# A change to a kernel

A Trainium2 kernel in Tile. Each change is traced through the code before it is run; then its result is given, and at the end why.

## The inputs

From the reference program:

~~~python
D_MODEL = 1024
BATCH = 1
SEQ = 1024
DEPTH = 2
POOL_WINDOWS = (2, 4, 8, 16)
POOL_GROUP = D_MODEL // 8
POOL_WIDTH = POOL_GROUP * len(POOL_WINDOWS)
SSM_D_INNER = D_MODEL
SSM_HEAD_DIM = 64
SSM_HEADS = SSM_D_INNER // SSM_HEAD_DIM
SSM_GROUPS = 2
SSM_STATE = 128
SSM_CONV = 4
SSM_CHUNK = 128
SSM_CONV_DIM = SSM_D_INNER + 2 * SSM_GROUPS * SSM_STATE
EVEN_IN = POOL_WIDTH + SSM_D_INNER + SSM_CONV_DIM + SSM_HEADS
EVEN_MIX = POOL_WIDTH + SSM_D_INNER
FOX_HEADS = 8
FOX_HEAD_DIM = 64
FOX_WIDTH = FOX_HEADS * FOX_HEAD_DIM
MLA_HEADS = 8
MLA_NOPE = 64
MLA_ROPE = 32
MLA_V = 64
MLA_Q_RANK = 512
MLA_KV_RANK = 256
ROPE_THETA = 10000.0
ODD_IN = 3 * FOX_WIDTH + FOX_HEADS + MLA_Q_RANK + MLA_KV_RANK + MLA_ROPE
ODD_MIX = FOX_WIDTH + MLA_HEADS * MLA_V
ATTN_BLOCK = 128
D_FF = -(-8 * D_MODEL // (3 * 256)) * 256
DEEPNORM_ALPHA = (2 * DEPTH) ** 0.25
DEEPNORM_BETA = (8 * DEPTH) ** -0.25
N_EVEN = (DEPTH + 1) // 2
N_ODD = DEPTH // 2
LN_EPS = 1e-5
RMS_EPS = 1e-6
~~~

The reference program's inputs, by name, type and shape:

~~~text
x: float32 [1, 1024, 1024]
even_w_in: float32 [1, 1024, 3088]
pool_w: float32 [1, 4, 128, 128]
pool_scale: float32 [1, 512]
conv_w: float32 [1, 4, 1536]
conv_b: float32 [1, 1536]
dt_bias: float32 [1, 16]
a_log: float32 [1, 16]
d_skip: float32 [1, 16]
ssm_norm_w: float32 [1, 1024]
even_w_out: float32 [1, 1536, 1024]
odd_w_in: float32 [1, 1024, 2344]
fgate_b: float32 [1, 8]
q_norm_w: float32 [1, 512]
w_uq: float32 [1, 512, 768]
kv_norm_w: float32 [1, 256]
w_ukv: float32 [1, 256, 1024]
odd_w_out: float32 [1, 1024, 1024]
ffn_w_gate: float32 [2, 1024, 2816]
ffn_w_up: float32 [2, 1024, 2816]
ffn_w_down: float32 [2, 2816, 1024]
ln_mix_g: float32 [2, 1024]
ln_mix_b: float32 [2, 1024]
ln_ffn_g: float32 [2, 1024]
ln_ffn_b: float32 [2, 1024]
~~~

## The kernel

This version passes the check below. Parts that the changes do not touch are left out, as marked.

~~~python
import math
from contextlib import ExitStack
import numpy as np
import concourse.bass as bass
import concourse.tile as tile
from concourse import mybir
from concourse._compat import with_exitstack
F32 = mybir.dt.float32
F32R = mybir.dt.float32r
BF16 = mybir.dt.bfloat16
AF = mybir.ActivationFunctionType
ALU = mybir.AluOpType
AX = mybir.AxisListType
PSUM = bass.MemoryType.PSUM
P = 128
T = 1024
D = 1024
KT = D // P
NT = T // P
D_FF = 2816
NFF = D_FF // P
POOL_WINDOWS = (2, 4, 8, 16)
ALPHA = 4.0 ** 0.25
LN_EPS = 1e-5
RMS_EPS = 1e-6
BIG_NEG = -3.0e38
NCH = T // P
V_CONVW, V_CONVB, V_NORMW, V_DSKIP, V_PSCALE, V_QN, V_KVN, V_DTB, V_FGB, V_ALOG, V_LN, V_N = (
    0, 48, 60, 68, 76, 80, 84, 86, 87, 88, 104, 152)
C_ID, C_TRI, C_TMASK, C_SEL, C_CNT, C_N = 0, 128, 256, 384, 416, 480
def run_all(gen):
    for _ in gen:
        pass
def weave(chain, fill, done):
    live = True
    def pull():
        nonlocal live
        if live:
            try:
                next(fill)
            except StopIteration:
                live = False
    for want in chain:
        if isinstance(want, str):
            while want not in done:
                assert live, want
                pull()
        else:
            for _ in range(want):
                pull()
    while live:
        pull()
class Trunk:
    def __init__(self, ctx, tc, ap):
        self.tc = tc
        self.nc = tc.nc
        self.ap = ap
        self.big = ctx.enter_context(tc.tile_pool(name="big", bufs=47))
        self.cst = ctx.enter_context(tc.tile_pool(name="cst", bufs=1))
        self.sm = ctx.enter_context(tc.tile_pool(name="sm", bufs=4))
        self.pp = ctx.enter_context(tc.tile_pool(name="pp", bufs=1, space=PSUM))
        self.uid = 0
        self.ahead = 1
        self.tail = 4
        self.dma_ahead = 2
        self.w_fox = (1, 1, 2, 2)
        self.lag_fox, self.lag_mla = 1, 1
        self.w_lat = (4, 4, 5, 5)
        self.w_mla = (1, 1, 1, 1)
        self.constants()
    def nm(self, s):
        self.uid += 1
        return f"{s}_{self.uid}"
    def slot(self, shape=(P, 1024), dt=F32, name="b"):
        return self.big.tile(list(shape), dt, tag="big", name=self.nm(name))
    def ps(self, tag, bufs):
        return self.pp.tile([P, 1024 if tag == "pa" else 512], F32, tag=tag, name=self.nm(tag), bufs=bufs)
    def pa(self):
        return self.ps("pa", 2)
    def pb(self):
        return self.ps("pb", 2)
    def pc(self, w):
        return self.ps(("pv", "pf")[w % 2], 1)
    def small(self, shape, tag, dt=F32, bufs=4):
        return self.sm.tile(list(shape), dt, tag=tag, name=self.nm(tag), bufs=bufs)
    def constants(self):
        nc, c = self.nc, self.cst
        self.con = c.tile([P, C_N], F32, name="con")
        nc.sync.dma_start(out=self.con, in_=self.ap["consts"])
        self.vec = c.tile([P, V_N], F32, name="vec")
        nc.scalar.dma_start(out=self.vec, in_=self.ap["vecs"])
        self.ident = self.con[:, C_ID:C_ID + P]
        self.tri = self.con[:, C_TRI:C_TRI + P]
        self.cnt = self.con[:, C_CNT:C_CNT + 64]
        self.idb = c.tile([P, P], BF16, name="idb")
        nc.vector.tensor_copy(out=self.idb, in_=self.ident)
        self.mskb = c.tile([P, P], BF16, name="mskb")
        nc.vector.tensor_scalar(out=self.mskb, in0=self.con[:, C_TMASK:C_TMASK + P],
                                scalar1=BIG_NEG, scalar2=None, op0=ALU.mult)
        self.zerob = c.tile([P, P], BF16, name="zerob")
        nc.vector.memset(self.zerob, 0.0)
        self.ones = c.tile([P, P], F32, name="ones")
        nc.vector.memset(self.ones, 1.0)
        self.sel = c.tile([P, 24], F32R, name="sel")
        nc.vector.tensor_copy(out=self.sel, in_=self.con[:, C_SEL:C_SEL + 24])
    def hi(self, out, in_, scale=None):
        if scale is None:
            self.nc.scalar.copy(out=out, in_=in_)
        else:
            self.nc.scalar.activation(out=out, in_=in_, func=AF.Copy if isinstance(scale, float) else AF.Identity,
                                      scale=scale)
    def lo(self, out, in_, hi, scale=None, eng=None):
        eng = eng or self.nc.vector
        if scale is None:
            eng.tensor_tensor(out=out, in0=in_, in1=hi.bitcast(F32), op=ALU.subtract)
        else:
            eng.scalar_tensor_tensor(out=out, in0=in_, scalar=scale, in1=hi.bitcast(F32),
                                     op0=ALU.mult, op1=ALU.subtract)
    def split(self, src, scale=None, eng=None, cols=1024, name="s"):
        h = self.slot((P, cols), F32R, name + "h")
        l = self.slot((P, cols), F32R, name + "l")
        self.hi(h, src, scale)
        self.lo(l, src, h, scale, eng)
        return h, l
    def load_raw(self, src, cols=1024, q=None, name="w"):
        raw = self.slot((P, cols), F32, name + "r")
        (q or self.nc.sync).dma_start(out=raw, in_=src)
        return raw
    def weight(self, src, cols=1024, eng=None, q=None, name="w"):
        raw = self.load_raw(src, cols, q, name)
        return self.split(raw, cols=cols, eng=eng, name=name)
    def mm3_y(self, out, pairs):
        n = len(pairs)
        mm = self.nc.tensor.matmul
        for i, (lh, ll, rh, rl) in enumerate(pairs):
            mm(out=out, lhsT=lh, rhs=rh, start=i == 0, stop=False)
            mm(out=out, lhsT=lh, rhs=rl, start=False, stop=False)
            mm(out=out, lhsT=ll, rhs=rh, start=False, stop=i == n - 1)
            if i % 4 == 3 or i == n - 1:
                yield
    def feat(self, w, xT, half, out):
        run_all(self.feat_y(w, xT, half, out))
    def feat_y(self, w, xT, half, out):
        wh, wl = (a.rearrange("p (k f) -> p k f", f=P) for a in w)
        s = slice(half * 512, half * 512 + 512)
        yield from self.mm3_y(out, [(wh[:, k], wl[:, k], xT[k][0][:, s], xT[k][1][:, s]) for k in range(len(xT))])
    def feat2_y(self, w, xT, ps):
        for h in range(2):
            yield from self.feat_y(w, xT, h, ps[:, h * 512:(h + 1) * 512])
    def tok_mm_y(self, t, lhs, ws, ps):
        ts = slice(t * P, (t + 1) * P)
        for h in range(2):
            s = slice(h * 512, h * 512 + 512)
            yield from self.mm3_y(ps[:, s], [(lhs[k][0][:, ts], lhs[k][1][:, ts], ws[k][0][:, s], ws[k][1][:, s])
                                             for k in range(len(lhs))])
    def tok_mm(self, t, lhs, ws):
        ps = self.pa()
        run_all(self.tok_mm_y(t, lhs, ws, ps))
        return ps
# ... lines 160 to 172 left out
    def ln_vecs(self, g, b):
        out = []
        for v in (g, b):
            s = self.slot(name="lnv")
            self.nc.gpsimd.dma_start(out=s, in_=v.partition_broadcast(P))
            out.append(s)
        return out
    def ln_stats(self, acc):
        nc = self.nc
        st = self.small((P, 2, 6), "bnst")
        for c in range(2):
            nc.vector.bn_stats(out=st[:, c, :], in_=acc[:, c * 512:(c + 1) * 512])
        mv = self.small((P, 2), "bnmv")
        nc.vector.bn_aggr(out=mv, in_=st)
        return mv, self.rsqrt_small(mv[:, 1:2], 1, LN_EPS)
    def make_xT(self, accs, half, xT, ln):
        nc = self.nc
        s = slice(half * 512, half * 512 + 512)
        for k in range(KT):
            ps = self.pb() if k % 2 else self.pc(k // 2)
            for j in range(4):
                nc.tensor.transpose(out=ps[:, j * P:(j + 1) * P],
                                    in_=accs[half * 4 + j][:, k * P:(k + 1) * P], identity=self.ident)
            raw = self.slot((P, 512), name="xr")
            c = V_LN + 16 * ln + k
            nc.scalar.activation(out=raw, in_=ps, func=AF.Identity, scale=self.vec[:, c:c + 1],
                                 bias=self.vec[:, c + 8:c + 9])
            self.hi(xT[k][0][:, s], raw)
            self.lo(xT[k][1][:, s], raw, xT[k][0][:, s], eng=nc.gpsimd if k % 2 else nc.vector)
    def new_xT(self):
        return [(self.slot(dt=F32R, name="xh"), self.slot(dt=F32R, name="xl")) for _ in range(KT)]
    def finish(self, accs, gb, evac, ln=None, store=None, nxt=None):
        nc = self.nc
        if ln is None:
            gb = self.ln_vecs(*gb)
            for t in range(NT):
                evac(t)
                acc = accs[t]
                mv, r = self.ln_stats(acc)
                nc.vector.scalar_tensor_tensor(out=acc, in0=acc, scalar=mv[:, 0:1], in1=gb[0],
                                               op0=ALU.subtract, op1=ALU.mult)
                nc.vector.scalar_tensor_tensor(out=acc, in0=acc, scalar=r, in1=gb[1], op0=ALU.mult, op1=ALU.add)
                nc.sync.dma_start(out=store[t * P:(t + 1) * P, :], in_=acc)
            return
        self.xT = xT = self.new_xT()
        for t in range(NT):
            evac(t)
            if t in (0, 2):
                next(nxt)
            acc = accs[t]
            mv, r = self.ln_stats(acc)
            nmr = self.small((P, 1), "nmr")
            nc.vector.scalar_tensor_tensor(out=nmr, in0=mv[:, 0:1], scalar=-1.0, in1=r, op0=ALU.mult, op1=ALU.mult)
            nc.scalar.activation(out=acc, in_=acc, func=AF.Identity, scale=r, bias=nmr)
            if t % 4 == 3:
                self.make_xT(accs, t // 4, xT, ln)
        def late():
            v = self.ln_vecs(*gb)
            for t in range(NT):
                nc.gpsimd.tensor_tensor(out=accs[t], in0=accs[t], in1=v[0], op=ALU.mult)
                nc.vector.tensor_tensor(out=accs[t], in0=accs[t], in1=v[1], op=ALU.add)
                if store is not None:
                    nc.gpsimd.dma_start(out=store[t * P:(t + 1) * P, :], in_=accs[t])
                yield 1
        self.late = late
    def ffn(self, l, accs, ln, store, nxt=None):
        nc, ap = self.nc, self.ap
        raw, wgu = {}, {}
        def load(j):
            if j < NFF:
                raw[j] = [self.load_raw(ap["ffn_w_gate"][l, j]), self.load_raw(ap["ffn_w_up"][l, j]),
                          self.load_raw(ap["ffn_w_down"][l, j * P:(j + 1) * P, :])]
        def split_gu(j):
            if j < NFF:
                wgu[j] = [self.split(raw[j][i], eng=nc.gpsimd, name="wgu") for i in range(2)]
        def gu(j):
            h = self.slot(name="h")
            for half in range(2):
                s = slice(half * 512, half * 512 + 512)
                pg = self.pb()
                self.feat(wgu[j][0], xT, half, pg)
                nc.scalar.activation(out=h[:, s], in_=pg, func=AF.Silu)
                pu = self.pc(half)
                self.feat(wgu[j][1], xT, half, pu)
                nc.vector.tensor_tensor(out=h[:, s], in0=h[:, s], in1=pu, op=ALU.mult)
            del wgu[j]
            return h
        first = [True]
        def down(grp, t):
            ps = self.tok_mm(t, [g[0] for g in grp], [g[1] for g in grp])
            if first[0]:
                nc.vector.scalar_tensor_tensor(out=accs[t], in0=accs[t], scalar=ALPHA, in1=ps,
                                               op0=ALU.mult, op1=ALU.add)
            else:
                nc.vector.tensor_tensor(out=accs[t], in0=accs[t], in1=ps, op=ALU.add)
        raw[0] = [self.load_raw(ap["ffn_w_gate"][l, 0]), self.load_raw(ap["ffn_w_up"][l, 0])]
        yield
        split_gu(0)
        yield
        xT = self.xT
        raw[0].append(self.load_raw(ap["ffn_w_down"][l, 0:P, :]))
        pend = []
        for j in range(NFF):
            load(j + 1)
            h = gu(j)
            if j == 0:
                run_all(self.late())
            if pend and j < NFF - self.tail + 1:
                for t in range(NT):
                    down(pend, t)
                first[0] = False
                pend = []
            split_gu(j + 1)
            pend.append((self.split(h, name="h"), self.split(raw.pop(j)[2], eng=nc.gpsimd, name="wd")))
        gb = (ap["ln_ffn_g"][l], ap["ln_ffn_b"][l])
        self.finish(accs, gb, lambda t: down(pend, t), ln, store, nxt)
    def log1p_exp(self, x, shape, sign):
        nc = self.nc
        ab, e, z = (self.small(shape, n, bufs=1) for n in ("sp_a", "sp_e", "sp_z"))
        nc.vector.scalar_tensor_tensor(out=ab, in0=x, scalar=-1.0, in1=x, op0=ALU.mult, op1=ALU.max)
        nc.scalar.activation(out=e, in_=ab, func=AF.Exp, scale=-1.0)
        nc.vector.tensor_scalar(out=z, in0=e, scalar1=2.0, scalar2=None, op0=ALU.add)
        nc.vector.reciprocal(out=z, in_=z)
        nc.vector.tensor_tensor(out=z, in0=z, in1=e, op=ALU.mult)
# ... lines 297 to 304 left out
    def tok_transpose(self, xb, n):
        nc = self.nc
        ps = self.pb()
        for c in range(NCH):
            nc.tensor.transpose(out=ps[:, c * n:(c + 1) * n], in_=xb[:, c * P:(c + 1) * P],
                                identity=self.ident[0:n, 0:n])
        x = self.small((P, NCH * n), "sp_x", bufs=1)
        nc.vector.tensor_copy(out=x, in_=ps[:, 0:NCH * n])
        return x
    def cum_rows(self, da, n, st=None):
# ... lines 315 to 322 left out
        for q in range(2):
            ps = self.pb()
            for c in range(4):
                nc.tensor.matmul(out=ps[0:32 + n, c * P:(c + 1) * P], lhsT=dup[:, 4 * q + c], rhs=self.tri,
                                 start=True, stop=True)
            s = slice(q * 512, q * 512 + 512)
            nc.scalar.copy(out=st[0:32, s], in_=ps[0:32])
            nc.scalar.copy(out=tmp[32:32 + n, s], in_=ps[32:32 + n])
            nc.vector.tensor_tensor(out=st[32:32 + n, s], in0=ps[32:32 + n], in1=tmp[32:32 + n, s].bitcast(F32),
                                    op=ALU.subtract)
        return st
    def preload(self, units, i, ws):
        raw, spl = ws
        while len(raw) < min(i + 1 + self.ahead + self.dma_ahead, len(units)):
            u = units[len(raw)]
            raw.append(self.load_raw(u[1], u[2], q=u[4] if len(u) > 4 else None) if u[1] is not None else None)
        while len(spl) < min(i + 1 + self.ahead, len(units)):
            n = len(spl)
            spl.append(self.split(raw[n], cols=units[n][2], eng=self.nc.gpsimd, name="w")
                       if raw[n] is not None else None)
            raw[n] = None
    def units_y(self, units, done, ws):
        for i, unit in enumerate(units):
            name, body = unit[0], unit[3]
            self.preload(units, i, ws)
            w, ws[1][i] = ws[1][i], None
            yield from body(w)
            done.add(name)
    def even(self, accs, scratch, nxt):
        nc, ap = self.nc, self.ap
        xT = []
        vec, con = self.vec, self.con
        R = 80
        st = {}
        c3 = lambda a: a.rearrange("p (c l) -> p c l", l=P)
        def dt_evac(ps):
            xb = self.slot(name="xb")[0:16]
            nc.scalar.activation(out=xb, in_=ps[0:16], func=AF.Identity, bias=vec[0:16, V_DTB:V_DTB + 1])
            st["xb"] = xb
        def dt_chain():
            x = self.tok_transpose(st.pop("xb"), 16)
            v3 = lambda a: a.rearrange("p (c h) -> p c h", h=16)
            dt = self.cst.tile([P, P], F32, name="dt")
            sp = self.log1p_exp(x, (P, P), 1)
            nc.vector.tensor_copy(out=dt, in_=sp)
            ea = self.cst.tile([P, 16], F32, name="ea")
# ... lines 369 to 376 left out
            acs = self.cst.tile([P, P], F32, name="acs")
            cdec = self.cst.tile([P, P], F32, name="cdec")
            dec = self.cst.tile([P, P], F32, name="dec")
# ... lines 380 to 385 left out
        def u_body(g):
            def body(w):
                ps = self.pa()
                yield from self.feat2_y(w, xT, ps)
                u_rest(g, ps)
            return body
# ... lines 392 to 408 left out
        def conv_body(dst, key, ci):
            def body(w):
                ps = self.pa()
                yield from self.feat2_y(w, xT, ps)
                y = self.slot(name="cv")
                cw = vec[:, V_CONVW + 4 * ci:V_CONVW + 4 * ci + 4]
                nc.scalar.activation(out=y, in_=ps, func=AF.Identity, scale=cw[:, 3:4],
                                     bias=vec[:, V_CONVB + ci:V_CONVB + ci + 1])
                for sh in (1, 2, 3):
                    nc.vector.scalar_tensor_tensor(out=y[:, sh:], in0=ps[:, :T - sh], scalar=cw[:, 3 - sh:4 - sh],
                                                   in1=y[:, sh:], op0=ALU.mult, op1=ALU.add)
                nc.scalar.activation(out=y, in_=y, func=AF.Silu)
                dst[key] = y
            return body
        def z_body(t):
            def body(w):
                ps = self.pa()
                yield from self.feat2_y(w, xT, ps)
                zt[t] = self.slot(name="z")
                nc.scalar.activation(out=zt[t], in_=ps, func=AF.Silu)
            return body
        wt = ap["even_wt"]
        units = [(f"u{g}", wt[g], 1024, u_body(g)) for g in range(1, 4)]
# ... lines 432 to 436 left out
        done = set()
        wo = ap["even_w_out"]
        def y_split(t):
            return self.split(ys.pop(t), scale=vec[:, V_NORMW + t:V_NORMW + t + 1], name="y")
        s1 = ([], [])
        def s1_body(i):
            def body(w):
                s1[0].append(y_split(i))
                s1[1].append(w)
                return iter(())
            return body
        def s1_mm(t):
            def body(w):
                ps = self.pa()
                yield from self.tok_mm_y(t, s1[0], s1[1], ps)
                accs.append(self.slot(name="acc"))
                nc.scalar.copy(out=accs[t], in_=ps)
            return body
        units += [(f"s{i}", wo[(4 + i) * P:(5 + i) * P, :], 1024, s1_body(i)) for i in range(4)]
        units += [(f"S{t}", None, 0, s1_mm(t)) for t in range(NT)]
        def first():
            w2 = [self.weight(ap["even_wdt"], q=nc.scalar), self.weight(wt[0])]
            for i in range(KT):
                xT.append(self.weight(ap["xT"][i * P:(i + 1) * P, :], q=(nc.sync, nc.scalar)[i % 2], name="x"))
            self.preload(units, 0, wpre)
            pss = [self.pa(), self.pa()]
            mm = nc.tensor.matmul
            for k in range(KT):
                for j in range(2):
                    wh, wl = (c3(a)[:, k] for a in w2[j])
                    for h in range(2):
                        s = slice(h * 512, h * 512 + 512)
                        o = pss[j][:, s]
                        mm(out=o, lhsT=wh, rhs=xT[k][0][:, s], start=k == 0, stop=False)
                        mm(out=o, lhsT=wh, rhs=xT[k][1][:, s], start=False, stop=False)
                        mm(out=o, lhsT=wl, rhs=xT[k][0][:, s], start=False, stop=k == KT - 1)
            dt_evac(pss[0])
            u_rest(0, pss[1])
        wpre = ([], [])
        def filler():
            first()
            yield from self.units_y(units, done, wpre)
        def bcast(cols, s, w):
            ps = self.pc(w)
            nc.tensor.matmul(out=ps, lhsT=cols, rhs=st["acr"][0:48, s], start=True, stop=True)
            return ps
        def prep_group(g):
            Bt, cbT = c3(self.slot(name="Bt")), c3(self.slot(name="cbT"))
            for q in range(2):
# ... lines 486 to 490 left out
                for c in range(4):
                    cs = slice((q * 4 + c) * P, (q * 4 + c + 1) * P)
                    nc.tensor.matmul(out=ps2[:, c * P:(c + 1) * P], lhsT=B[g][:, cs], rhs=C[g][:, cs],
                                     start=True, stop=True)
                nc.scalar.copy(out=Bt[:, q * 4:q * 4 + 4], in_=c3(ps))
                nc.vector.tensor_tensor(out=cbT[:, q * 4:q * 4 + 4], in0=c3(ps2),
                                        in1=self.tri.unsqueeze(1).to_broadcast([P, 4, P]), op=ALU.mult)
            return Bt, cbT
        def chain():
            yield "u1"
            yield from dt_chain()
            dtk, acs, dec, cdec = st["dt"], st["acs"], st["dec"], st["cdec"]
            v4 = lambda a: a.rearrange("p c (h n) -> p c h n", n=64)
            for g in range(2):
                yield f"C{g}"
                yield 2
                Bt, cbT = prep_group(g)
                for t in range(4 * g, 4 * g + 4):
                    h0 = 2 * t
                    yield f"x{t}"
                    xdt, xe, H = (c3(self.slot(name=n)) for n in ("xdt", "xe", "H"))
                    def xstep(q):
                        ps = self.pb()
                        c4 = slice(4 * q, 4 * q + 4)
                        for c in range(4):
                            nc.tensor.transpose(out=ps[:, c * P:(c + 1) * P],
                                                in_=xs[t][:, (4 * q + c) * P:(4 * q + c + 1) * P], identity=self.ident)
                        nc.vector.tensor_tensor(out=v4(xdt[:, c4]), in0=v4(c3(ps)),
                                                in1=dtk[:, c4, h0:h0 + 2].unsqueeze(3).to_broadcast([P, 4, 2, 64]),
                                                op=ALU.mult)
                        nc.gpsimd.tensor_tensor(out=v4(xe[:, c4]), in0=v4(xdt[:, c4]),
                                                in1=dec[:, c4, h0:h0 + 2].unsqueeze(3)
                                                .to_broadcast([P, 4, 2, 64]), op=ALU.mult)
                    M = []
                    def lstep(e):
                        h = 2 * t + e
                        L = self.slot(name="L")
                        l3 = c3(L)
                        for q in range(2):
                            ps = bcast(self.sel[0:48, h:h + 1].to_broadcast([48, P]),
                                       slice(q * 512, q * 512 + 512), q)
                            nc.vector.tensor_tensor(out=l3[:, q * 4:q * 4 + 4], in0=c3(ps),
# ... lines 533 to 562 left out
                    E = self.slot(name="E")
# ... lines 564 to 581 left out
                    for q in range(2):
                        ps = self.pc(q)
                        for c in range(4 * q, 4 * q + 4):
                            for e in range(2):
                                nc.tensor.matmul(out=ps[64 * e:64 * e + 64, (c % 4) * P:(c % 4 + 1) * P],
                                                 lhsT=xdt[:, c, 64 * e:64 * e + 64], rhs=M[e][:, c, :],
                                                 start=True, stop=True)
                        s = slice(q * 512, q * 512 + 512)
                        nc.vector.scalar_tensor_tensor(out=y[:, s], in0=y[:, s],
                                                       scalar=vec[:, V_DSKIP + t:V_DSKIP + t + 1], in1=ps,
                                                       op0=ALU.mult, op1=ALU.add)
                    nc.gpsimd.tensor_tensor(out=y[:, P:], in0=y[:, P:], in1=E[:, P:], op=ALU.add)
                    yield f"z{t}"
                    nc.vector.tensor_tensor(out=y, in0=y, in1=zt.pop(t), op=ALU.mult)
                    sq = self.slot(name="sq")
                    nc.scalar.activation(out=sq, in_=y, func=AF.Square)
                    if t == 0:
                        st["ssum"] = sq
                    else:
                        nc.gpsimd.tensor_tensor(out=st["ssum"], in0=st["ssum"], in1=sq, op=ALU.add)
                    ys[t] = y
        weave(chain(), filler(), done)
        raw = [self.load_raw(wo[k * P:(k + 1) * P, :]) for k in range(8, 12)]
        ws, yl = [], []
        for i in range(4):
            yl.append(y_split(4 + i))
            ws.append(self.split(raw[i], eng=nc.gpsimd, name="wo"))
        pool_y = []
        def pool_map(g):
            df = self.slot(name="df")
            nc.sync.dma_start(out=df, in_=scratch[g * P:(g + 1) * P, :])
            pw = self.small((P, P), "pw", bufs=2)
            nc.sync.dma_start(out=pw, in_=ap["pool_w"][g])
            h, l = self.slot(dt=F32R, name="ph"), self.slot(dt=F32R, name="pl")
            for q in range(2):
                s = slice(q * 512, q * 512 + 512)
                ps = self.pb()
                nc.tensor.matmul(out=ps, lhsT=pw, rhs=df[:, s], start=True, stop=True)
                sc = vec[:, V_PSCALE + g:V_PSCALE + g + 1]
                self.hi(h[:, s], ps, sc)
                self.lo(l[:, s], ps, h[:, s], sc)
            pool_y.append((h, l))
        ps = self.pc(0)
        for t in range(NT):
            nc.tensor.matmul(out=ps[:, 2 * t:2 * t + 2], lhsT=st["ssum"][:, t * P:(t + 1) * P], rhs=self.ones[:, 0:2],
                             start=True, stop=True)
        r = self.rsqrt_small(ps[:, 0:16], 16, RMS_EPS, 1.0 / D)
        for t in range(NT):
# ... lines 630 to 636 left out
            if t == 0:
                raw = [self.load_raw(wo[k * P:(k + 1) * P, :]) for k in range(4)]
            if t == 3:
                ws2 = [self.split(x, eng=nc.gpsimd, name="wo") for x in raw]
            if 2 <= t < 6:
                pool_map(t - 2)
        ws = ws2
        gb = (ap["ln_mix_g"][0], ap["ln_mix_b"][0])
        def last(t):
            ps = self.tok_mm(t, pool_y, ws)
            nc.vector.tensor_tensor(out=accs[t], in0=accs[t], in1=ps, op=ALU.add)
        self.finish(accs, gb, last, 0, None, nxt)
    def odd(self, accs, store, spill, nxt):
        nc, ap = self.nc, self.ap
        vec = self.vec
        SC_F = 0.125
        SC_M = 96.0 ** -0.5
        st = {}
        done = set()
        xT = []
        c3 = lambda a: a.rearrange("p (c l) -> p c l", l=P)
        def halves(w, src, evac):
            for h in range(2):
                ps = self.pc(1)
                yield from self.feat_y(w, src, h, ps)
                evac(ps, slice(h * 512, h * 512 + 512))
        def misc_body(w):
            kra, krb = self.slot(name="kra"), self.slot(name="krb")
            xb = self.slot(name="xb")[0:8]
            def evac(ps, s):
                nc.scalar.activation(out=xb[:, s], in_=ps[0:8], func=AF.Identity, bias=vec[0:8, V_FGB:V_FGB + 1])
                nc.vector.tensor_tensor(out=kra[64:96, s], in0=ps[64:96], in1=rope[64:96, s], op=ALU.mult)
                nc.vector.tensor_tensor(out=krb[64:96, s], in0=ps[96:128], in1=rope[96:128, s], op=ALU.mult)
            yield from halves(w, xT, evac)
            nc.gpsimd.tensor_tensor(out=kra[64:96], in0=kra[64:96], in1=krb[64:96], op=ALU.add)
            nc.vector.tensor_copy(out=krh, in_=kra[64:96])
            self.lo(krl, kra[64:96], krh, eng=nc.gpsimd)
            st["xb"] = xb
        def f_chain():
# ... lines 676 to 678 left out
            ps = self.pb()
            nc.tensor.matmul(out=ps[:, 0:64], lhsT=self.ones, rhs=lf, start=True, stop=True)
            pre = self.small((1, 64), "pre", bufs=1)
            nc.vector.tensor_copy(out=pre, in_=ps[0:1, 0:64])
# ... lines 683 to 686 left out
            st["fr"] = self.cum_rows(lf.rearrange("p (c h) -> p c h", h=8), 8, mix)
        def v_tiles(dst, vT, rows, nh, tag):
            w = 64 * nh
            per = 512 // w
            for q in range(NT // per):
                ps = self.pb()
                for c in range(per):
                    b = q * per + c
                    nc.tensor.transpose(out=ps[:, c * w:(c + 1) * w], in_=vT[rows, b * P:(b + 1) * P],
                                        identity=self.ident[rows, rows])
                for e in range(nh):
                    src = ps.rearrange("p (c e n) -> p c e n", e=nh, n=64)[:, :, e]
                    d = c3(dst[e])[:, q * per:(q + 1) * per]
                    self.hi(d[:, :, 0:64], src)
                    self.lo(d[:, :, 64:128], src, d[:, :, 0:64])
        def fox_units(p):
            def q_body(w):
                qs = [self.slot(dt=F32R, name="qs") for _ in range(2)]
                def evac(ps, s):
                    for e in range(2):
                        r = slice(64 * e, 64 * e + 64)
                        o = slice(64 - 64 * e, 128 - 64 * e)
                        self.hi(qs[e][r, s], ps[r], SC_F)
                        self.lo(qs[e][o, s], ps[r], qs[e][r, s], SC_F)
                yield from halves(w, xT, evac)
                st["q", p] = qs
            def k_body(w):
                kh = [self.slot(dt=F32R, name="kh") for _ in range(2)]
                kl = self.slot(dt=F32R, name="kl")
                def evac(ps, s):
                    for e in range(2):
                        r = slice(64 * e, 64 * e + 64)
                        o = slice(64 - 64 * e, 128 - 64 * e)
                        self.hi(kh[e][r, s], ps[r])
                        self.lo(kl[r, s], ps[r], kh[e][r, s])
                        nc.vector.tensor_copy(out=kh[e][o, s], in_=kh[e][r, s])
                yield from halves(w, xT, evac)
                st["k", p] = kh, kl
            def v_body(w):
                vT = self.slot(name="vT")
                vv = [self.slot(dt=F32R, name="vv") for _ in range(2)]
                yield from halves(w, xT, lambda ps, s: nc.scalar.copy(out=vT[:, s], in_=ps))
                v_tiles(vv, vT, slice(0, P), 2, "v")
                st["v", p] = vv
            wt = ap["odd_wt"]
            return [(f"q{p}", wt[p], 1024, q_body), (f"k{p}", wt[4 + p], 1024, k_body),
                    (f"v{p}", wt[8 + p], 1024, v_body)]
        cq, ckv = [], []
        def latent_units(base, n, wcol, width, out, name):
            raw = []
            lst = {}
            def mk(i):
                def body(w):
                    r = self.slot(name="craw")
                    sq = self.slot(name="sq")
                    def evac(ps, s):
                        nc.vector.tensor_copy(out=r[:, s], in_=ps)
                        nc.scalar.activation(out=sq[:, s], in_=ps, func=AF.Square)
                    yield from halves(w, xT, evac)
                    raw.append(r)
                    if i == 0:
                        lst["ss"] = sq
                    else:
                        nc.gpsimd.tensor_tensor(out=lst["ss"], in0=lst["ss"], in1=sq, op=ALU.add)
                    if i == n - 1:
                        yield from norm()
                return body
            def norm():
                ss = lst["ss"]
                ps = self.pb()
                for t in range(NT):
                    nc.tensor.matmul(out=ps[:, 2 * t:2 * t + 2], lhsT=ss[:, t * P:(t + 1) * P], rhs=self.ones[:, 0:2],
                                     start=True, stop=True)
                r = self.rsqrt_small(ps[:, 0:16], 16, RMS_EPS, 1.0 / width)
                yield
                rb = self.slot(name="rb")
                for q in range(2):
                    ps = self.pb()
                    for c in range(4):
                        t = 4 * q + c
                        nc.tensor.matmul(out=ps[:, c * P:(c + 1) * P], lhsT=r[:, 2 * t:2 * t + 1].to_broadcast([P, P]),
                                         rhs=self.ident, start=True, stop=True)
                    nc.scalar.copy(out=rb[:, q * 512:q * 512 + 512], in_=ps)
                yield
                for i in range(n):
                    nc.vector.tensor_tensor(out=raw[i], in0=raw[i], in1=rb, op=ALU.mult)
                    out.append(self.split(raw[i], scale=vec[:, wcol + i:wcol + i + 1], name="lat"))
                    yield
            return [(f"{name}{i}", ap["odd_wt"][base + i], 1024, mk(i)) for i in range(n)]
        kbuf = []
        def mla_units(h):
            def q_body(w):
                qr = self.slot(name="qr")
                qh, ql = self.slot(dt=F32R, name="qh"), self.slot(dt=F32R, name="ql")
                def evac(ps, s):
                    nc.scalar.mul(qr[0:64, s], ps[0:64], SC_M)
                    nc.vector.scalar_tensor_tensor(out=qr[64:128, s], in0=ps[64:128], scalar=SC_M,
                                                   in1=rope[64:128, s], op0=ALU.mult, op1=ALU.mult)
                yield from halves(w, cq, evac)
                self.hi(qh, qr)
                self.lo(ql, qr, qh)
                st["mq", h] = (qh, ql)
            def kv_body(w):
                if h < 3:
                    kbuf.append((self.slot(dt=F32R, name="kh"), self.slot(dt=F32R, name="kl")))
                    for r in (64, 96):
                        nc.vector.tensor_copy(out=kbuf[h][0][r:r + 32], in_=krh)
                        nc.vector.tensor_copy(out=kbuf[h][1][r:r + 32], in_=krl)
                kh, kl = kbuf[h % 3]
                vT = self.slot(name="vT")
                vv = [self.slot(dt=F32R, name="vv")]
                def evac(ps, s):
                    self.hi(kh[0:64, s], ps[0:64])
                    self.lo(kl[0:64, s], ps[0:64], kh[0:64, s])
                    nc.scalar.copy(out=vT[64:128, s], in_=ps[64:128])
                yield from halves(w, ckv, evac)
                v_tiles(vv, vT, slice(64, 128), 1, "m")
                st["mkv", h] = (kh, kl, vv[0])
            def body(w):
                yield from q_body([a[:, 0:512] for a in w])
                yield from kv_body([a[:, 512:768] for a in w])
            return [(f"mkv{h}", ap["w_u"][h], 768, body)]
        units = [("misc", ap["odd_wm"], 1024, misc_body)]
        for p in range(4):
            units += fox_units(p)
        units += latent_units(12, 4, V_QN, 512, cq, "cq") + latent_units(16, 2, V_KVN, 256, ckv, "ckv")
        for h in range(8):
            units += mla_units(h)
        wo = ap["odd_w_out"]
        g0 = ([], [])
        def g0_body(w):
            g0[len(g0[0]) > len(g0[1])].append(w)
            return iter(())
        def g0_mm(t):
            def body(w):
                a = self.slot(name="acc")
                nc.sync.dma_start(out=a, in_=store[t * P:(t + 1) * P, :])
                ts = slice(t * P, (t + 1) * P)
                for h in range(2):
                    s = slice(h * 512, h * 512 + 512)
                    ps = self.pc(h)
                    yield from self.mm3_y(ps, [(g0[0][k][0][:, ts], g0[0][k][1][:, ts], g0[1][k][0][:, s],
                                                g0[1][k][1][:, s]) for k in range(4)])
                    nc.vector.scalar_tensor_tensor(out=a[:, s], in0=a[:, s], scalar=ALPHA, in1=ps,
                                                   op0=ALU.mult, op1=ALU.add)
                accs.append(a)
            return body
        for i in range(4):
            units += [(f"o{i}", spill[i * P:(i + 1) * P, :], 1024, g0_body, nc.scalar),
                      (f"w{i}", wo[i * P:(i + 1) * P, :], 1024, g0_body)]
        units += [(f"G{t}", None, 0, g0_mm(t)) for t in range(NT)]
        ws = ([], [])
        for i in range(2):
            ws[0].append(self.load_raw(units[i][1]))
        yield
        for i in range(2):
            ws[1].append(self.split(ws[0][i], eng=nc.gpsimd, name="w"))
        yield
        xT.extend(self.xT)
        late = self.late
        rope = self.slot(name="rope")
        nc.scalar.dma_start(out=rope[64:128], in_=ap["rope"])
        mix = self.slot(dt=F32R, name="mix")
        krh, krl = mix[64:96], mix[96:128]
        def filler():
            yield from self.units_y(units, done, ws)
        def qk(pairs, u):
            out = []
            for i in (2 * u, 2 * u + 1):
                nk = (i + 1) * P
                ps = self.pa()
                if nk <= 512:
                    off, parts = 0, [(0, nk)]
                else:
                    off, parts = 512 - nk // 2, [(0, nk // 2), (nk // 2, nk)]
                S = ps[:, off:off + nk]
                qs = slice(i * P, (i + 1) * P)
                for a, b in parts:
                    for x, (l, r) in enumerate(pairs):
                        nc.tensor.matmul(out=S[:, a:b], lhsT=l[:, qs], rhs=r[:, a:b], start=x == 0,
                                         stop=x == len(pairs) - 1)
                        if x == 0 and b == nk:
                            nc.tensor.matmul(out=S[:, nk - P:nk], lhsT=self.idb, rhs=self.mskb, start=False,
                                             stop=False)
                out.append(S)
            return out
# ... lines 873 to 895 left out
        def pv(prob, vv, u, ot, e):
# ... lines 897 to 923 left out
            tmp = self.small((64, 256), "otmp", bufs=2)
            nc.scalar.copy(out=tmp, in_=po[64:128, 0:256])
            nc.vector.tensor_tensor(out=ot[0][64 * e:64 * e + 64, u * 256:(u + 1) * 256], in0=po[0:64, 0:256],
                                    in1=tmp, op=ALU.add)
            if e == 1 and u == NT // 2 - 1:
                nc.scalar.dma_start(out=spill[ot[1] * P:(ot[1] + 1) * P, :], in_=ot[0])
        def bias_row(h):
            nF = self.slot(name="nF")
            for q in range(2):
                s = slice(q * 512, q * 512 + 512)
                ps = self.pb()
                nc.tensor.matmul(out=ps, lhsT=self.sel[0:40, 16 + h:17 + h].to_broadcast([40, P]),
                                 rhs=st["fr"][0:40, s], start=True, stop=True)
                nc.scalar.copy(out=nF[:, s], in_=ps)
            return nF
        def heads():
            nxt = bias_row(0)
            for p in range(4):
                yield f"v{p}"
                ot = (self.slot(name="ot"), p)
                qs, kk, vv = (st.pop((n, p)) for n in "qkv")
                for e in range(2):
                    h = 2 * p + e
                    nF = nxt
                    r = slice(64 * e, 64 * e + 64)
                    yield ([(qs[e], kk[0][e]), (qs[e][r], kk[1][r])], nF, vv[e], ot, e)
                    nxt = bias_row(h + 1) if h < 7 else None
            for h in range(8):
                yield f"mkv{h}"
                if h % 2 == 0:
                    ot = (self.slot(name="ot"), 4 + h // 2)
                (qh, ql), (kh, kl, vv) = st.pop(("mq", h)), st.pop(("mkv", h))
                yield ([(qh, kh), (ql, kh), (qh, kl)], None, vv, ot, h % 2)
        def chain():
            yield "misc"
            yield 2
            yield from f_chain()
            yield from late()
            pend = []
            n = 0
            for hd in heads():
                if isinstance(hd, str):
                    yield hd
                    continue
                pairs, nF, vv, ot, e = hd
                for u in range(NT // 2):
                    prob = softmax(qk(pairs, u), nF)
                    pend.append((prob, vv, u, ot, e))
                    if len(pend) > (self.lag_fox if n < 8 else self.lag_mla):
                        pv(*pend.pop(0))
                    yield (self.w_fox if n < 6 else self.w_lat if n < 8 else self.w_mla)[u]
                n += 1
            for x in pend:
                pv(*x)
        weave(chain(), filler(), done)
        raw = []
# ... lines 980 to 982 left out
        os_, ws = [], []
# ... lines 984 to 987 left out
        def last(t):
            ps = self.tok_mm(t, os_, ws)
            nc.vector.tensor_tensor(out=accs[t], in0=accs[t], in1=ps, op=ALU.add)
        self.finish(accs, gb, last, 2, None, nxt)
@with_exitstack
def tile_trunk(ctx, tc, ap, out):
    k = Trunk(ctx, tc, ap)
    nc = k.nc
    accs = []
    dram = ctx.enter_context(tc.tile_pool(name="dram", bufs=1, space=bass.MemoryType.DRAM))
    store = dram.tile([T, D], F32, name="store")
    scratch = dram.tile([4 * P, T], F32, name="scratch")
    spill = dram.tile([D, T], F32, name="spill")
# ... lines 1001 to 1007 left out
    run_all(f1)
def consts():
    c = np.zeros((P, C_N), np.float32)
    i = np.arange(P)
# ... lines 1012 to 1023 left out
def rope_table():
    f = np.power(np.float32(10000.0), -np.arange(16, dtype=np.float32) / np.float32(16))
    a = (np.arange(T, dtype=np.float32)[None, :] * f[:, None]).astype(np.float64)
    c, s = np.cos(a), np.sin(a)
    return np.concatenate([c, c, -s, s]).astype(np.float32)
def prepare(i):
    i = {n: np.asarray(a) for n, a in i.items()}
    wt = lambda w: np.ascontiguousarray(
        w.reshape(w.shape[0] // P, P, w.shape[1] // P, P).transpose(2, 1, 0, 3).reshape(w.shape[1] // P, P, -1))
# ... lines 1033 to 1077 left out
def kernel(**inputs):
    import concourse.bacc as bacc
    from concourse.bass_utils import run_bass_kernel_spmd
    arrays = {f"in_{n}_dram": a for n, a in prepare(inputs).items()}
    nc = bacc.Bacc("TRN2", target_bir_lowering=False, num_devices=1)
    ap = {n[3:-5]: nc.dram_tensor(n, a.shape, mybir.dt.from_np(a.dtype), kind="ExternalInput").ap()
          for n, a in arrays.items()}
    out = nc.dram_tensor("out_0_dram", (T, D), F32, kind="ExternalOutput").ap()
    with tile.TileContext(nc) as tc:
        tile_trunk(tc, ap, out)
    r = run_bass_kernel_spmd(nc, [arrays], core_ids=[0])
    return r.results[0]["out_0_dram"].reshape(1, T, D)
~~~

## The check

Each version is built for the chip and then run in the instruction-level simulator with its race detector on. The run must end, and the outputs must be finite and agree with the reference within bounds. A version can fail by a data race, a semaphore race, a deadlock, NaN or inf, wrong values, a read of memory that it has not written, or a refusal by the build. The simulator fills memory that was never written with NaN and refuses most reads of bytes that still belong to an earlier tile. Tile gives a tile its slot at its first write; tiles of one tag take their slots in the order in which the code first writes them, while other ready work may be reordered; a deadlock over slots is found when the kernel is built.

## Change 1, to the kernel above

~~~diff
--- before.py
+++ after.py
@@ -61,7 +61,8 @@
         self.pp = ctx.enter_context(tc.tile_pool(name="pp", bufs=1, space=PSUM))
         self.uid = 0
         self.ahead = 1
-        self.tail = 4
+        self.xlag = 2
+        self.tail = (3, 4)
         self.dma_ahead = 2
         self.w_fox = (1, 1, 2, 2)
         self.lag_fox, self.lag_mla = 1, 1
@@ -86,22 +87,24 @@
     def constants(self):
         nc, c = self.nc, self.cst
         self.con = c.tile([P, C_N], F32, name="con")
-        nc.sync.dma_start(out=self.con, in_=self.ap["consts"])
+        nc.gpsimd.dma_start(out=self.con, in_=self.ap["consts"])
         self.vec = c.tile([P, V_N], F32, name="vec")
-        nc.scalar.dma_start(out=self.vec, in_=self.ap["vecs"])
+        nc.gpsimd.dma_start(out=self.vec, in_=self.ap["vecs"])
         self.ident = self.con[:, C_ID:C_ID + P]
         self.tri = self.con[:, C_TRI:C_TRI + P]
         self.cnt = self.con[:, C_CNT:C_CNT + 64]
         self.idb = c.tile([P, P], BF16, name="idb")
+        self.mskb = c.tile([P, P], BF16, name="mskb")
+        self.zerob = c.tile([P, P], BF16, name="zerob")
+        self.ones = c.tile([P, P], F32, name="ones")
+        self.sel = c.tile([P, 24], F32R, name="sel")
+    def derive(self):
+        nc = self.nc
         nc.vector.tensor_copy(out=self.idb, in_=self.ident)
-        self.mskb = c.tile([P, P], BF16, name="mskb")
         nc.vector.tensor_scalar(out=self.mskb, in0=self.con[:, C_TMASK:C_TMASK + P],
                                 scalar1=BIG_NEG, scalar2=None, op0=ALU.mult)
-        self.zerob = c.tile([P, P], BF16, name="zerob")
         nc.vector.memset(self.zerob, 0.0)
-        self.ones = c.tile([P, P], F32, name="ones")
         nc.vector.memset(self.ones, 1.0)
-        self.sel = c.tile([P, 24], F32R, name="sel")
         nc.vector.tensor_copy(out=self.sel, in_=self.con[:, C_SEL:C_SEL + 24])
     def hi(self, out, in_, scale=None):
         if scale is None:
@@ -224,15 +227,17 @@
             nmr = self.small((P, 1), "nmr")
             nc.vector.scalar_tensor_tensor(out=nmr, in0=mv[:, 0:1], scalar=-1.0, in1=r, op0=ALU.mult, op1=ALU.mult)
             nc.scalar.activation(out=acc, in_=acc, func=AF.Identity, scale=r, bias=nmr)
+            if t == 7:
+                next(nxt)
             if t % 4 == 3:
                 self.make_xT(accs, t // 4, xT, ln)
         def late():
             v = self.ln_vecs(*gb)
             for t in range(NT):
-                nc.gpsimd.tensor_tensor(out=accs[t], in0=accs[t], in1=v[0], op=ALU.mult)
+                nc.vector.tensor_tensor(out=accs[t], in0=accs[t], in1=v[0], op=ALU.mult)
                 nc.vector.tensor_tensor(out=accs[t], in0=accs[t], in1=v[1], op=ALU.add)
                 if store is not None:
-                    nc.gpsimd.dma_start(out=store[t * P:(t + 1) * P, :], in_=accs[t])
+                    nc.sync.dma_start(out=store[t * P:(t + 1) * P, :], in_=accs[t])
                 yield 1
         self.late = late
     def ffn(self, l, accs, ln, store, nxt=None):
@@ -255,8 +260,8 @@
                 pu = self.pc(half)
                 self.feat(wgu[j][1], xT, half, pu)
                 nc.vector.tensor_tensor(out=h[:, s], in0=h[:, s], in1=pu, op=ALU.mult)
+                yield h
             del wgu[j]
-            return h
         first = [True]
         def down(grp, t):
             ps = self.tok_mm(t, [g[0] for g in grp], [g[1] for g in grp])
@@ -270,14 +275,18 @@
         split_gu(0)
         yield
         xT = self.xT
+        g = gu(0)
+        next(g)
+        yield
         raw[0].append(self.load_raw(ap["ffn_w_down"][l, 0:P, :]))
         pend = []
         for j in range(NFF):
             load(j + 1)
-            h = gu(j)
+            for h in (gu(j) if j else g):
+                pass
             if j == 0:
                 run_all(self.late())
-            if pend and j < NFF - self.tail + 1:
+            if pend and j < NFF - self.tail[l] + 1:
                 for t in range(NT):
                     down(pend, t)
                 first[0] = False
@@ -341,8 +350,10 @@
             spl.append(self.split(raw[n], cols=units[n][2], eng=self.nc.gpsimd, name="w")
                        if raw[n] is not None else None)
             raw[n] = None
-    def units_y(self, units, done, ws):
+    def units_y(self, units, done, ws, first=0):
         for i, unit in enumerate(units):
+            if i < first:
+                continue
             name, body = unit[0], unit[3]
             self.preload(units, i, ws)
             w, ws[1][i] = ws[1][i], None
@@ -454,10 +465,20 @@
             return body
         units += [(f"s{i}", wo[(4 + i) * P:(5 + i) * P, :], 1024, s1_body(i)) for i in range(4)]
         units += [(f"S{t}", None, 0, s1_mm(t)) for t in range(NT)]
+        s2 = ([], [])
+        def s2_body(i):
+            def body(w):
+                s2[1].append(w)
+                return iter(())
+            return body
+        units += [(f"r{i}", wo[(8 + i) * P:(9 + i) * P, :], 1024, s2_body(i)) for i in range(4)]
         def first():
-            w2 = [self.weight(ap["even_wdt"], q=nc.scalar), self.weight(wt[0])]
+            w2 = [self.weight(ap["even_wdt"], q=nc.scalar)]
             for i in range(KT):
+                if i == 1:
+                    w2.append(self.weight(wt[0], q=nc.scalar))
                 xT.append(self.weight(ap["xT"][i * P:(i + 1) * P, :], q=(nc.sync, nc.scalar)[i % 2], name="x"))
+            self.derive()
             self.preload(units, 0, wpre)
             pss = [self.pa(), self.pa()]
             mm = nc.tensor.matmul
@@ -508,6 +529,7 @@
                 for t in range(4 * g, 4 * g + 4):
                     h0 = 2 * t
                     yield f"x{t}"
+                    yield self.xlag
                     xdt, xe, H = (c3(self.slot(name=n)) for n in ("xdt", "xe", "H"))
                     def xstep(q):
                         ps = self.pb()
@@ -601,11 +623,8 @@
                         nc.gpsimd.tensor_tensor(out=st["ssum"], in0=st["ssum"], in1=sq, op=ALU.add)
                     ys[t] = y
         weave(chain(), filler(), done)
-        raw = [self.load_raw(wo[k * P:(k + 1) * P, :]) for k in range(8, 12)]
-        ws, yl = [], []
-        for i in range(4):
-            yl.append(y_split(4 + i))
-            ws.append(self.split(raw[i], eng=nc.gpsimd, name="wo"))
+        ws = s2[1]
+        yl = [y_split(4 + i) for i in range(4)]
         pool_y = []
         def pool_map(g):
             df = self.slot(name="df")
@@ -654,12 +673,15 @@
         st = {}
         done = set()
         xT = []
+        leading = [True]
         c3 = lambda a: a.rearrange("p (c l) -> p c l", l=P)
         def halves(w, src, evac):
             for h in range(2):
                 ps = self.pc(1)
                 yield from self.feat_y(w, src, h, ps)
                 evac(ps, slice(h * 512, h * 512 + 512))
+                if h == 0 and leading:
+                    yield
         def misc_body(w):
             kra, krb = self.slot(name="kra"), self.slot(name="krb")
             xb = self.slot(name="xb")[0:8]
@@ -724,8 +746,8 @@
                 st["k", p] = kh, kl
             def v_body(w):
                 vT = self.slot(name="vT")
+                yield from halves(w, xT, lambda ps, s: nc.scalar.copy(out=vT[:, s], in_=ps))
                 vv = [self.slot(dt=F32R, name="vv") for _ in range(2)]
-                yield from halves(w, xT, lambda ps, s: nc.scalar.copy(out=vT[:, s], in_=ps))
                 v_tiles(vv, vT, slice(0, P), 2, "v")
                 st["v", p] = vv
             wt = ap["odd_wt"]
@@ -806,8 +828,9 @@
                 yield from q_body([a[:, 0:512] for a in w])
                 yield from kv_body([a[:, 512:768] for a in w])
             return [(f"mkv{h}", ap["w_u"][h], 768, body)]
-        units = [("misc", ap["odd_wm"], 1024, misc_body)]
-        for p in range(4):
+        q0, k0, v0 = fox_units(0)
+        units = [q0, v0, ("misc", ap["odd_wm"], 1024, misc_body), k0]
+        for p in range(1, 4):
             units += fox_units(p)
         units += latent_units(12, 4, V_QN, 512, cq, "cq") + latent_units(16, 2, V_KVN, 256, ckv, "ckv")
         for h in range(8):
@@ -843,13 +866,22 @@
             ws[1].append(self.split(ws[0][i], eng=nc.gpsimd, name="w"))
         yield
         xT.extend(self.xT)
+        lead = [units[i][3](ws[1][i]) for i in range(2)]
+        for g in lead:
+            for _ in range(3):
+                next(g)
+        leading.clear()
+        yield
         late = self.late
         rope = self.slot(name="rope")
         nc.scalar.dma_start(out=rope[64:128], in_=ap["rope"])
         mix = self.slot(dt=F32R, name="mix")
         krh, krl = mix[64:96], mix[96:128]
         def filler():
-            yield from self.units_y(units, done, ws)
+            for g, u in zip(lead, units):
+                yield from g
+                done.add(u[0])
+            yield from self.units_y(units, done, ws, 2)
         def qk(pairs, u):
             out = []
             for i in (2 * u, 2 * u + 1):
@@ -939,7 +971,8 @@
         def heads():
             nxt = bias_row(0)
             for p in range(4):
-                yield f"v{p}"
+                for n in "qkv":
+                    yield f"{n}{p}"
                 ot = (self.slot(name="ot"), p)
                 qs, kk, vv = (st.pop((n, p)) for n in "qkv")
                 for e in range(2):
~~~

### Trace

Step 1. The hunks in order.
- `__init__`: `self.xlag = 2`; `tail` becomes `(3, 4)`, indexed by layer.
- `constants`: `con` and `vec` load on the gpsimd queue; the writes of `idb, mskb, zerob, ones, sel` move to `derive()`.
- `finish`: a third `next(nxt)` at t == 7; in `late` the multiply moves to vector and the store to sync.
- `ffn`: `gu` becomes a generator (tags big, pb, pv, pf); half 0 of unit 0 is emitted early.
- `units_y`: gains `first`.
- `even`: units `r0..r3` load `wo` rows 8..11; `first()` is reordered and calls `derive`; the chain yields `xlag`.
- `odd`: `leading`, `lead`, units reordered to q0, v0, misc, k0; `vv` creation moves; `heads` waits for q, k and v.

Step 2. Are the derived constants written before they are read? The even chain begins with `yield "u1"`, so `weave` pulls the filler and `first()` runs with `self.derive()` before the preload and every chain matmul. The weights split earlier use only `copy` and `subtract`, no constant. `ident`, `tri` and `vec` are views of DMA-written tiles. The readers of `sel`, `ones`, `idb` come later. The new queue carries F32 to F32, so no cast is involved. Closed.

Step 3. `first()`: `w2` starts with one pair; at `i == 1` the second is appended, before `w2[j]` for j = 0, 1. KT is 8, so the append always happens. Both pairs and all eight xT pairs exist before the matmuls.

Step 4. Do the generators have enough yields for three `next` calls? `ffn`: one after the gate and up loads, one after `split_gu(0)`, one after `next(g)`. `odd`: one after the loads, one after the splits, one after `lead`. So t = 0, 2, 7 each land on a yield and no StopIteration is raised. `self.xT` is assigned before the loop, and `late = self.late` stays after the third yield, when `finish` has set it. The driver lines in `tile_trunk` are left out; the printed `run_all(f1)` drains to the end.

Step 5. `gu(0)` at t == 7 runs half 0 only: `s = slice(0, 512)`, written by `make_xT(accs, 0, ...)` at t == 3. It yields `h`. Later `for h in (gu(j) if j else g)` resumes half 1 into the same `h`, then runs `del wgu[j]`. For j = 1..21 the loop gives two yields and `h` is the last. `raw[0]` gets its third entry before `raw.pop(0)[2]`. Each half of h is complete before `split(h)`.

Step 6. Tail: for l = 0, flush while j < 22 - 3 + 1 = 20. The last flush is at j = 19, leaving 19, 20, 21: three entries, 12 slots. For l = 1 the last is j = 18, leaving four, as before. Every entry is still applied once, and `first[0]` is cleared at j = 1. Closed.

Step 7. The `odd` lead. `feat_y` over 8 pairs yields at i = 3 and i = 7. Three `next` calls in `halves` therefore give two matmul yields, then `evac` of half 0 and the `leading` yield. q0 and v0 both end there, reading `xT[...][:, 0:512]`. After `leading.clear()` each resumes at h = 1. pf has one buffer; q0's bank is read by its `evac` before v0's first write, and v0's before `make_xT` half 1 uses pf. No cycle in that order.

Step 8. Does the filler replay a unit? `zip(lead, units)` finishes units 0 and 1 and adds their names; `units_y(..., 2)` skips both. `ws[0]` and `ws[1]` hold two entries, so `preload` at i = 2 loads indices 2..5 and splits 2 and 3. misc is unit 2; `rope` and `mix` exist before `filler` runs. Since k0 now follows v0, the old wait on v alone would be short, and `yield f"{n}{p}"` for q, k and v covers the pop.

Step 9. `late`: both operations on F32 SBUF tiles are legal on VectorE. The Trainium skill says in "VectorE: DVE Perf Modes" that same-engine program order does not make a read-after-write safe, but Tile tracks the accesses and emits the waits. The sync store into the `store` tile and its later load in `g0_mm` are dependent through the tracked DRAM tile. No race.

Step 10. Slots, 47 of tag big. Even finish at t = 3: accs 8, pool_y 8, ws 8, wgu 4, xT 16 = 44, leaving 3 for `xr`, the same as before. At t = 7 the new h comes after `evac(7)`, the last reader of pool_y and ws, so 16 slots are on their way back. ffn 0 finish: accs 8 + pend 12 + next weights 4 + xT 16 = 40; the lead's qs 2 and vT 1 also follow the last `down`.

Step 11. Odd start, at `ln_vecs` in `late`: accs 8, xT 16, rope 1, mix 1, qs 2, vv 2, split weights 4, raw 2, k0 3 = 39, then lnv 2 = 41. The yields inside `f_chain` are left out; a few more filler units still fit.

Step 12. Does the filler being farther ahead overfill the heads phase? A fox unit gives 4 yields, a pair 12, and a pair of heads pulls 12, so the lead is steady. After misc there are 1 + 2 + 8 pulls plus those of `f_chain`, and only k0 is left of pair 0, so the filler enters pair 1 by about 7 yields; formerly about 1. Late in a pair: xT 16, rope and mix 2, weights 6, current pair 4, next pair 7, the one after up to 5, ot 1, nF 2 = 43. The probability tiles lie in `softmax`, left out, so this sum cannot be closed; it is the tightest place.

Step 13. Even, `r` units: they follow S7, and their raws are loaded about three units ahead. The four pairs give 8 slots, held for the loop after `weave`. By then s1's 16 and xT's 16 are past their last readers. `weave` drains the filler, so `s2[1]` holds four pairs in row order 8..11, matching `yl` 4..7 as before.

Step 14. Could `xlag` pull `s1_body` ahead of `ys.pop(3)`? Two more pulls per t are 8 before ys[3]. The middle of the unit list is left out, but the x and z units of t = 4..7 alone need 8 × 4 = 32 pulls; if these stand before s0, as the chain's waits suggest, 8 does not reach it.

Step 15. Weighing. Names, orders, dependencies and dtypes close on printed lines. No fault is established; the residual risk is a slot deadlock in the odd heads phase. The riskiest new access is q0's early read of xT half 0, closed by `make_xT` at t == 3 with the slice 0:512. The forecast is a pass.

Verdict before the run: it passes the check (chance of passing: 70 in 100).

### Result

The version passed the check.

## Why change 1 passed

A near version deadlocked:

~~~text
DeadlockException: Deadlock detected!
Tile pf_1188_8222 (needed by I-8223, InstMatmult from kernel.py::139) is waiting for a slot of tag 'pf' of pool 'pp' (bufs=1); all of that tag's slots are held by pf_1186_8196.
Tile pb_1203_8310 (needed by I-8311, InstMatmult from kernel.py::197) is waiting for a slot of tag 'pb' of pool 'pp' (bufs=2); all of that tag's slots are held by pb_1195_8274, pb_1199_8292.
If the tiles on a line above must be live at the same time, raise bufs= for their tag or give some of them another tag.
  line 1115, in kernel: with tile.TileContext(nc) as tc:
~~~

From that version to this one:

~~~diff
--- before.py
+++ after.py
@@ -674,4 +674,5 @@
         done = set()
         xT = []
+        leading = [True]
         c3 = lambda a: a.rearrange("p (c l) -> p c l", l=P)
         def halves(w, src, evac):
@@ -680,4 +681,6 @@
                 yield from self.feat_y(w, src, h, ps)
                 evac(ps, slice(h * 512, h * 512 + 512))
+                if h == 0 and leading:
+                    yield
         def misc_body(w):
             kra, krb = self.slot(name="kra"), self.slot(name="krb")
@@ -866,6 +869,7 @@
         lead = [units[i][3](ws[1][i]) for i in range(2)]
         for g in lead:
-            next(g)
-            next(g)
+            for _ in range(3):
+                next(g)
+        leading.clear()
         yield
         late = self.late
~~~

The easiest place to break is the early lead of `q0` and `v0`. Both write tag `pf`, which has one buffer, and `make_xT` for half 1 comes after them.

`feat_y` yields twice per half. The third `next(g)` therefore emits `evac` and stops at `if h == 0 and leading:`. `q0`'s bank is read, and its `qs` slots claimed, before `v0` writes `pf`.

The near version called `next(g)` twice, which stops after the matmuls with `evac` not yet emitted. Counting names forward, `pf_1186` is likely q0's, 1187 `vT` and `pf_1188` v0's. `v0` waits for `pf`. q0's `evac` is emitted only after `make_xT`, so its first write to `qs` stands behind the `xr` tiles in tag `big`. The k = 2 `xr` needs a `pf` that stands behind `pf_1188`: a cycle.

The same count makes `pb_1195` and `pb_1199` k = 3 and 5. Their `xr` writes queue behind that of k = 2, so `pb_1203`, k = 7, finds no slot.

The rule is the check's: tiles of one tag are first written in code order. The `pf` and `pb` holders come from the message.

On a chip. No chip run of this version is shown, and a pass in the simulator leaves that open.

The trace in hindsight. Step 7 decided it: three `next` calls reach `evac`, so `pf` is free for `v0` and then for `make_xT`; the near run confirms that this order matters.

Step 15 named the early read of xT half 0 as riskiest and put the residual risk in the heads phase; the near version broke instead in the lead that step 7 had examined.

Step 12's sum of 43 recounts correctly but leaves out the probability tiles in `softmax`. Its 12 pulls per pair hold only for heads 0 to 5, since `w_lat` gives heads 6 and 7 18 pulls each. Step 14 rests on a guess about the unit order, and steps 4 and 11 touch left-out lines. The pass settles the slot doubts of steps 10 to 13 for this build, and shows that `ys.pop` met no missing key.

To carry over. When a generator is advanced early by a fixed number of `next` calls, count its yields and check that the read which frees a one-buffer PSUM tag is emitted before that tag's next write, or, if it is emitted later, that neither the read nor its own output slots queue behind tiles that need the tag.
